# A change to a kernel

A Trainium2 kernel in raw Bass. Each change is traced through the code before it is run; then its result is given, and at the end why.

## The inputs

From the reference program:

~~~python
D_MODEL = 1024
BATCH = 1
SEQ = 256
DEPTH = 2
HEAD_DIM = 64
MIX_WIDTH = D_MODEL
DIFF_WIDTH = MIX_WIDTH // 2
MOBA_WIDTH = MIX_WIDTH - DIFF_WIDTH
DIFF_HEADS = DIFF_WIDTH // (2 * HEAD_DIM)
DIFF_V_DIM = 2 * HEAD_DIM
MOBA_HEADS = MOBA_WIDTH // HEAD_DIM
PROJ_WIDTH = 3 * DIFF_WIDTH + 3 * MOBA_WIDTH
N_BIAS_HEADS = DIFF_HEADS + MOBA_HEADS
D_FF = ((8 * D_MODEL // 3 + 127) // 128) * 128
CONV_WIDTH = 3
DIFF_Q_BLOCK = 128
MOBA_BLOCK = 256
MOBA_TOPK = 3
MOBA_Q_CHUNK = 64
REL_BUCKETS = 32
REL_MAX_EXACT = REL_BUCKETS // 2
REL_MAX_DISTANCE = 1024
NORM_EPS = 1e-6
GRID_W = 64
CTX_LEN = 256
CONV_W = 1024
CONV_K = 3
N_HEADS = 8
N_KV_HEADS = 2
HEAD_DIM_2 = 128
GROUP = N_HEADS // N_KV_HEADS
Q_BLOCK = 128
ROPE_THETA = 10000.0
ROPE_AXIS_DIM = HEAD_DIM_2 // 2
ROPE_PAIRS = ROPE_AXIS_DIM // 2
ATTN_SCALE = HEAD_DIM_2 ** -0.5
GLA_HEADS = 4
GLA_DK = D_MODEL // 2
GLA_DV = D_MODEL
GLA_DKH = GLA_DK // GLA_HEADS
GLA_DVH = GLA_DV // GLA_HEADS
GLA_RANK = 16
def setup_inputs(seed=0):
    out = dict(first_inputs(seed))
    for name, value in second_inputs(seed + 1).items():
        if name != "x":
            out[name + "_2"] = value
    return out
def setup_inputs(seed=0):
    import zlib
    import numpy as np
    out = dict(_drawn_inputs(seed))
    spreads = {}
    factors = {'qk_norm_g': 3.873,
     'diff_subln_g': 4.694,
     'ln_ffn_g': 3.244,
     'conv_b': 3.219,
     'g_post_2': 16.659,
     'q_norm_g_2': 33.803,
     'k_norm_g_2': 30.843,
     'b_decay_fwd_2': 21.482,
     'b_decay_bwd_2': 8.0,
     'gla_norm_g_2': 32.101,
     'b_gate_2': 8.0}
    for name, (base, spread) in spreads.items():
        noise = np.random.default_rng([zlib.crc32(name.encode()), seed]).standard_normal(out[name].shape)
        drawn = base * np.exp(spread * noise) if base else spread * noise
        out[name] = __import__('jax').numpy.asarray(drawn.astype(out[name].dtype))
    for name, factor in factors.items():
        out[name] = (out[name] * factor).astype(out[name].dtype)
    return out
~~~

## The kernel

This version passes the check below. Parts that the changes do not touch are left out, as marked.

~~~python
import concourse.bass as bass
from concourse import mybir
import math
import numpy as np
F32 = mybir.dt.float32
F32R = mybir.dt.float32r
U8 = mybir.dt.uint8
I32 = mybir.dt.int32
ALU = mybir.AluOpType
ACT = mybir.ActivationFunctionType
AX = mybir.AxisListType
ADD, SUB, MUL, MAX, MIN = ALU.add, ALU.subtract, ALU.mult, ALU.max, ALU.min
EPS = 1e-6
BUCKET_STARTS = list(range(17)) + [21, 27, 35, 46, 59, 77, 99, 128, 166, 216]
# ... lines 15 to 17 left out
for _name, _n in (("ln_attn", 16), ("ln_ffn", 16), ("qkg", 8), ("subg", 2), ("cw", 2 * 3 * 44), ("cb", 88),
                  ("c", 16), ("b_ada", 48), ("g_pre", 16), ("g_post", 16), ("cw2", 48), ("glag", 4),
                  ("b_gate", 48)):
    PCOLS[_name] = _at
# ... lines 22 to 27 stand in the diff
LEVELS = (64, 32, 16, 8, 4, 2, 1)
class Engine:
    def __init__(self, name, sem):
        self.name, self.sem, self.count, self.todo, self.seen, self.n = name, sem, 0, [], {}, 0
    def wait(self, *tokens):
        for t in tokens:
            if t is None:
                continue
            sem, value = t
            key = id(sem)
            if self.seen.get(key, 0) < value:
                self.seen[key] = value
                self.todo.append(lambda e, s=sem, v=value: e.wait_ge(s, v))
    def run(self, fn, after=(), inc=True):
        self.wait(*after)
# ... lines 43 to 49 left out
    def last(self):
        return (self.sem, self.count) if self.count else None
class Dma:
    def __init__(self, sem):
        self.sem, self.count = sem, 0
    def start(self, eng, out, in_, after=()):
        eng.wait(*after)
        self.count += 16
        eng.todo.append(lambda e, o=out, i=in_, s=self.sem: e.dma_start(o, i).then_inc(s, 16))
        return (self.sem, self.count)
def V(ap, *dims, off=0):
    return bass.AP(ap.tensor, ap.offset + off, [list(ap.ap[0])] + [list(d) for d in dims])
def program(nc, order, A, sems, sb, banks, out):
    PE, AC, DV, PO, SP = (Engine(n, sems[n]) for n in ("pe", "act", "dve", "pool", "sp"))
    used = []
    MARKS.clear()
    def act(o, i, func, after=(), scale=1.0, bias=None, accum=None):
        kw = {}
        if bias is not None:
            kw["bias"] = bias
        if accum is not None:
            kw["accum_out"] = accum
        return AC.run(lambda e: e.activation(o, i, func, scale=scale, **kw), after)
    def tt(E, o, a, b, op, after=()):
        return E.run(lambda e: e.tensor_tensor(o, a, b, op), after)
    def ts(E, o, a, s1, s2, op0, op1, after=()):
# ... lines 76 to 78 left out
    def stt(o, a, s, b, op0, op1, after=()):
        return DV.run(lambda e: e.scalar_tensor_tensor(out=o, in0=a, scalar=s, in1=b, op0=op0, op1=op1), after)
    def copy(E, o, i, after=()):
        return E.run(lambda e: e.tensor_copy(o, i), after)
    def red(o, i, op, after=(), negate=None):
        return DV.run(lambda e: e.tensor_reduce(out=o, in_=i, axis=AX.X, op=op, negate=negate), after)
    def mm(o, l, r, start, stop, after=(), inc=False):
        PE.n += l.dtype == F32
        return PE.run(lambda e: e.matmul(o, l, r, start=start, stop=stop), after, inc)
    def tp(o, i, ident, after=(), inc=False):
        return PE.run(lambda e: e.transpose(o, i, ident), after, inc)
    def mark(label):
        MARKS.append((label, PE.n))
    def fence():
        return [e.last() for e in (PE, AC, DV, PO)]
# ... lines 94 to 97 left out
        def get(self):
            for _ in self.ids:
                b = self.ids[self.at % len(self.ids)]
                self.at += 1
                if free[b] is not None:
                    toks, free[b] = free[b], None
                    return b, banks[b], toks
            raise AssertionError("every bank of the ring is held")
# ... lines 106 to 114 left out
    def load_upto(n):
        while order is not None and st["load"] <= n and st["load"] < len(order):
# ... lines 117 to 119 left out
            name, idx, cols, kind = order[u]
# ... lines 121 to 165 left out
        _, _, s, q, _ = ready.pop(u)
# ... lines 167 to 189 left out
    def rsqrt(dst, ss, inv, n, after=()):
# ... lines 191 to 201 left out
    def norm_stats(tiles, junk, DG, after):
# ... lines 203 to 205 left out
        for i, t in enumerate(tiles):
# ... lines 207 to 209 left out
            else:
                DV.wait(*after[i], *prev)
# ... lines 212 to 227 left out
    def norm_T(tiles, junk, DG, ring, gain, after, done, side=(), ahead=0):
        side = iter(side)
        dg = norm_stats(tiles, junk, DG, after)
        for _ in range(ahead):
            next(side, None)
        for _ in norm_products(tiles, DG, dg, ring, gain, after, done):
            next(side, None)
        drain(side)
    def gain_mod(l, s, HV, mode, free_):
        MT, GP = sb["MODT"], sb["GP"]
# ... lines 238 to 254 left out
    def group_T(P, col, hi, lo, n0, n1, after, xh=None, xl=None, hdone=None):
# ... lines 256 to 258 left out
        PE.wait(*after)
        hdone = hdone or {}
        for kt in range(8):
            PE.wait(*hdone.get(kt, ()))
# ... lines 263 to 266 left out
    def group_T_half(P, n, hi, lo, after, part, hdone):
        wh, wl = (a.rearrange("p (k c) -> p k c", k=8) for a in (hi, lo))
        PE.wait(*after)
        for kt in range(4 * part, 4 * part + 4):
            PE.wait(*hdone[kt])
# ... lines 272 to 275 left out
    def group_N_gen(name, g, tiles, ring, hdone, res, xh=None, xl=None, by_tile=False):
# ... lines 277 to 279 left out
        def part(i, t, u, hi, lo):
            wh, wl = (a.rearrange("p (k c) -> p k c", k=2) for a in (hi, lo))
            P = got[i][1]
            PE.wait(*got[i][2])
            s = slice(t * 128, (t + 1) * 128)
            for j in range(2):
                kt = 2 * u + j
                PE.wait(*hdone.get(kt, ()))
# ... lines 288 to 291 left out
        if by_tile:
# ... lines 293 to 295 left out
            for i, t in enumerate(tiles):
                for u, (hi, lo, wt) in enumerate(us):
                    PE.wait(*wt)
# ... lines 299 to 304 left out
        for u in range(4):
            hi, lo, wt = get_w(name, g * 4 + u)
            PE.wait(*wt)
# ... lines 308 to 317 left out
        for _ in g:
            pass
    def weave(main, side, ratio=1, steps=None):
        live = True
        acc = 0.0
        n = 0
        while steps is None or n < steps:
            n += 1
            try:
                next(main)
            except StopIteration:
                break
            acc += ratio
            while live and acc >= 1:
                try:
                    acc -= next(side) or 1
                except StopIteration:
                    live = False
        if live and steps is None:
            drain(side)
# ... lines 338 to 340 left out
    low7 = Ring([0, 1, 2, 3, 4, 5, 6])
# ... lines 342 to 346 left out
    mod_done = {0: [], 1: []}
    def ada_steps():
        MT = sb["MODT"]
        for l in range(1):
            for g in range(6):
                b, P, fr = ada_ring.get()
                for u in range(4):
                    w, _, wt = get_w("w_ada", l * 24 + g * 4 + u, kind="raw")
                    PE.wait(t_cs, *fr, *wt)
# ... lines 356 to 370 left out
                if g == 5:
                    k2 = stt(sb["GP"][:, l, :, :], MT[:, l, 8:16, :], 1.0, V(par("g_pre", l * 8, 8), [1, 8], [0, 2]),
# ... lines 373 to 377 left out
    def ada_dve(ring):
        MT, ACC = sb["MODT"], sb["ACC"]
        F = fence()
        acc_free, turn = [F, F], None
        def end(g, toks):
            for s in range(2):
                b, P, fr = ring.get()
                PE.wait(*fr, *toks)
# ... lines 386 to 398 left out
        for g in range(6):
            last = [None, None]
# ... lines 401 to 419 left out
        k2 = stt(sb["GP"][:, 1, :, :], MT[:, 1, 8:16, :], 1.0, V(par("g_pre", 8, 8), [1, 8], [0, 2]), ADD, MUL, [k])
        mod_done[1] = [k, k2]
        yield
    def fill_ada(groups):
        for _ in range(groups):
            for end in ada:
                yield
                if end:
                    break
    BIAS = sb["BIAS"]
    def bias_strips():
        b, P, fr = hi4.get()
        tk = mm(P[0:12, 0:384], sb["RB"][0:32, 0:12], sb["OH"][0:32, 0:384], True, True, fr + [T_bias_in], inc=True)
# ... lines 433 to 443 left out
    QKT, VN, YN, QKN = sb["QKT"], sb["VN"], sb["YN"], sb["QKN"]
    x_done = [[T_x], [T_x]]
    for l in range(2):
# ... lines 447 to 450 left out
        for j in range(2):
            a0 = (l * 4 + 2 * j) * 64
            k1 = tt(DV, sb["LT"][:, 0:64], lr[:, a0:a0 + 64], lr[:, a0 + 64:a0 + 128], MUL, [T_bias_in, T_x, DV.last()])
            k2 = red(sm[:, j:j + 1], sb["LT"][:, 0:64], ADD, [k1])
            k.append(act(sm[:, 2 + j:3 + j], sm[:, j:j + 1], ACT.Exp, [k2]))
        k1 = tt(DV, sm[:, 4:5], sm[:, 3:4], sm[:, 2:3], SUB, k)
# ... lines 457 to 460 left out
        def gain1(name):
            def f(kt, b, P, tk):
                g = par(name, l * 8 + kt)
                a = act(HH[:, kt, 0:256], P[:, 0:256], ACT.Copy, [tk], scale=g)
                d = stt(HL[:, kt, 0:256], P[:, 0:256], g, HH[:, kt, 0:256].bitcast(F32), MUL, SUB, [a])
                let(b, d)
                return [a, d]
            return f
# ... lines 469 to 475 stand in the diff
        mark(f"b1.{l} qkv")
        qk_done, v_done = {}, {}
        pend = None
        FQ = fence()
        def qk_finish(sec, kn):
            for half in range(2):
                b, P, fr = all8.get()
                PE.wait(*fr)
# ... lines 484 to 494 left out
        for sec in range(6):
# ... lines 496 to 512 left out
            for t, (b, P, tk) in enumerate(got):
                k2 = tt(DV, QKN[:, sec % 2, t, :].rearrange("p (h d) -> p h d", d=64),
# ... lines 515 to 522 left out
        FA = fence()
        e_done, e_free, pt_free = {}, [FA] * 4, [FA] * 2
# ... lines 525 to 527 left out
        def scores(u):
# ... lines 529 to 534 left out
            kk = QKT[p0:p0 + 64, fam * 8 + 4 + ft, :]
            PE.wait(*fr, qk_done[(fam * 3, ft // 2)], qk_done[(fam * 3 + 1, ft // 2)])
# ... lines 537 to 572 left out
        def trans(u):
            e = u % 4
            b, P, fr = tp_ring.get()
            PE.wait(*fr, e_done[u])
# ... lines 577 to 584 left out
        def values(u):
# ... lines 586 to 588 left out
            if fam == 0:
                h, dv, per = s // 2, 128, 2
                c0 = h * 128
            else:
                h, dv, per = s, 64, 4
# ... lines 594 to 598 left out
            PE.wait(*fr, pt_done[u], *v_done.values())
# ... lines 600 to 620 left out
        def attn1():
            us = [u for u in range(16)]
            tr_ = [u for u in us if u >= 8 or u % 2 == 1]
            ev = []
            for u in range(20):
                if u < 16:
                    scores(u)
                if 0 <= u - 1 < 16:
                    probs(u - 1)
                if u - 2 in tr_:
                    trans(u - 2)
                if u - 3 in tr_:
# ... lines 633 to 640 stand in the diff
            weave(attn1(), norm_products((2, 3), sb["DG1"], dgc, Ring([7]), gain_mod(0, 1, sb["XN1"], "dve", hvf),
                                         ctx_after, hd2), 0.5)
            norm_prev += [x for v in hvf for x in v]
        mark(f"b1.{l} wout")
        yd = {}
        for kt2 in range(4):
            b, P, fr = all8.get()
            PE.wait(*fr, *y_done)
            for f in range(2):
                for t in range(2):
                    kt = kt2 * 2 + f
                    tk = tp(P[:, (f * 2 + t) * 128:(f * 2 + t + 1) * 128], YN[:, t, kt * 128:(kt + 1) * 128], IDENT,
                            inc=f == 1 and t == 1)
# ... lines 654 to 657 left out
            a = act(oh, Pv, ACT.Copy, [tk, t_cols], scale=g)
            d = stt(ol, Pv, g, oh.bitcast(F32), MUL, SUB, [a])
            let(b, d)
            yd[2 * kt2] = yd[2 * kt2 + 1] = [a, d]
        xd = [[], []]
        for g in range(2):
            for t, (b, P, tk) in enumerate(group_N(f"w_out{l}", g, (0, 1), all8, yd, by_tile=g == 1)):
                xs = sb["XS"][:, t, g * 512:(g + 1) * 512]
                k = tt(DV, xs, P[:, :], xs, ADD, [tk])
                let(b, k)
# ... lines 668 to 674 stand in the diff
        for i in (4, 5, 6, 7):
            free[i] = None
        FF = fence()
# ... lines 678 to 680 left out
        def ff_up(j):
# ... lines 682 to 687 left out
            C = sb["FC"]
# ... lines 689 to 713 left out
        def ff_down(j):
            hi, lo, wt = get_w(f"w_down{l}", j)
            s = j % 3
            PE.wait(*wt, *a_done[j])
            for t in range(2):
                for g in range(2):
                    b, P, fr = accs[t * 2 + g]
                    PE.wait(*fr)
# ... lines 722 to 734 left out
        x_done = [[], []]
        for t in range(2):
            for g in range(2):
                b, P, _ = accs[t * 2 + g]
                xs = sb["XS"][:, t, g * 512:(g + 1) * 512]
                k = tt(DV, xs, P[:, :], xs, ADD, [tk])
                let(b, k)
                x_done[t].append(k)
    mark("b2")
    spill = [Dma(sems["sp0"]), Dma(sems["sp1"])]
    sp_done = [spill[0].start(PO, A["xscr"][0, 0:256, :].rearrange("(t p) d -> p t d", p=128),
                              sb["XS"][:, 0:2, :], x_done[0] + x_done[1])]
    sp_done.append(spill[1].start(PO, A["xscr"][0, 256:512, :].rearrange("(t p) d -> p t d", p=128),
                                  sb["XS"][:, 2:4, :], [T_const]))
    x_done += [[T_const], [T_const]]
    gdma, tdma, wdma, rdma = Dma(sems["gd"]), Dma(sems["td"]), Dma(sems["wd"]), Dma(sems["rdl"])
# ... lines 751 to 771 stand in the diff
        for i in range(2):
            g = sb["GN"][:, i, :]
            t_rope.append(tt(DV, sb["ROPE"][:, i, 0, :, :], sb["ROPE"][:, i, 0, :, :],
                             V(g, [0, 2], [1, 128]), MUL, [tt_, k]))
            for t in range(2):
                for hf in range(2):
# ... lines 778 to 785 stand in the diff
            norm_T((0, 1), sb["JUNK"], sb["DG2"], low7, gain_mod(0, 0, sb["HV"], "act", hvf), [F0] * 2, hd,
                   ada)
        mark(f"b2.{l} gla in")
        F1 = fence()
        GQ, GK, GV = sb["GQ"], sb["GK"], sb["GV"]
        tiles4 = (0, 1, 2, 3)
        hi, lo, wt = get_w(f"wr{l}", 0, cols=256)
        b, P, fr = all8.get()
        wh, wl = (a.rearrange("p (k c) -> p k c", k=8) for a in (hi, lo))
        PE.wait(*wt, *fr)
        for kt in range(8):
            PE.wait(*hd[kt])
# ... lines 798 to 825 left out
        def gla(ring):
            LA, E4, B, TRI = sb["LA"], sb["E4"], sb["BC"], sb["TRI"]
            attT, attX, ST, KE = sb["ATT"], sb["ATX"], sb["ST"], sb["KE"]
            state_done = []
            for s in (1, 0):
                full = s in streams
                F = fence() + sp_done
                got, ks, la = {}, {}, []
                for i in range(5):
                    if i < 4:
                        b, P, fr = ring.get()
                        c = s * 256 + (i // 2) * 128
                        tk = mm(P[:, :], sb["RT"][0:33, c:c + 128], sb["WDEC"][:, (i % 2) * 512:(i % 2 + 1) * 512],
                                True, True, fr + [k_rt, t_wd, k1s], inc=True)
                        got[i] = (b, P, tk)
                    if i >= 1:
                        b, P, tk = got[i - 1]
                        ka = act(E4[:, i - 1, :], P[:, :], ACT.Abs, [tk] + F)
                        kb = ts(DV, LA[:, i - 1, :], P[:, :], 0.0, None, MIN, None, [ka] + F)
                        let(b, kb)
                        ks[i - 1] = (act(E4[:, i - 1, :], E4[:, i - 1, :], ACT.Exp, [ka], scale=-1.0), kb)
                    yield
                for i in range(4):
                    k = act(E4[:, i, :], E4[:, i, :], ACT.Ln, [ks[i][0], t_one], bias=sb["ONE"][:, 0:1])
                    la.append(tt(DV, LA[:, i, :], LA[:, i, :], E4[:, i, :], SUB, [k, ks[i][1]]))
                yield
                bd = []
                for i in range(5):
                    if i < 4:
                        d, hp = i // 2, i % 2
                        b, P, fr = ring.get()
                        PE.wait(*fr, *la)
                        for hh in range(2):
                            h = hp * 2 + hh
                            o = hh * 256
                            sl = slice(h * 128, (h + 1) * 128)
                            if d == 0:
                                mm(P[:, o:o + 256], LA[:, 0, sl], TRI[:, 0:256], True, False)
                                tk = mm(P[:, o + 128:o + 256], LA[:, 2, sl], TRI[:, 0:128], False, True, inc=True)
# ... lines 865 to 868 left out
                    if i >= 1:
                        d, hp = (i - 1) // 2, (i - 1) % 2
                        b, P, tk = got[i - 1]
                        k = act(B[:, d, hp * 2:hp * 2 + 2, :].rearrange("p h n -> p (h n)"), P[:, :], ACT.Copy, [tk] + F)
                        let(b, k)
                        bd.append(k)
                    yield
                q = GQ[:, :, s * 256:(s + 1) * 256]
                kk = GK[:, :, s * 256:(s + 1) * 256]
                sdone = bd + [gk_done, gq_done, gv_done, la[-1]]
                ad = [None, None]
# ... lines 880 to 998 stand in the diff
                        if i < 4:
                            d, hp = i // 2, i % 2
                            M, km = dm[d]
                            b, P, fr = ring.get()
                            PE.wait(*fr, *km)
                            for hh in range(2):
                                for t in range(2):
                                    tk = tp(P[:, (hh * 2 + t) * 128:(hh * 2 + t + 1) * 128],
                                            M[:, hp * 2 + hh, t * 128:(t + 1) * 128], IDENT, inc=hh == 1 and t == 1)
                            k = act(KE[:, i, :, :].rearrange("p a n -> p (a n)"), P[:, :], ACT.Copy,
# ... lines 1009 to 1011 left out
                        if 1 <= i < 5:
                            d, hp = (i - 1) // 2, (i - 1) % 2
                            b, P, fr = ring.get()
                            PE.wait(*fr, got[i - 1])
# ... lines 1016 to 1021 left out
                        if 2 <= i < 6:
                            d, hp = (i - 2) // 2, (i - 2) % 2
# ... lines 1024 to 1031 left out
                for h in range(5):
                    if h < 4:
                        b, P, fr = ring.get()
                        PE.wait(*fr, *ad, *xd_)
                        if s == 0:
                            PE.wait(*state_done, *dm[0][1], *dm[1][1])
# ... lines 1038 to 1060 left out
                for t in range(2):
                    v = V(GV[:, s * 2 + t, 0:1], [256, 4], [1, 256])
                    og_done.append(tt(PO, v, v, V(gs[:, 1, t * 4:t * 4 + 1], [1, 4], [0, 256]), MUL, [k]))
                yield
        og_done = []
        AF = sb["AF"]
        fA = fence()
        wk = {"af": [fA, fA]}
        af_done = []
        ns = 1 if last else 2
        def branch_a(ring):
            for ft in range(8):
                i = ft % 2
                c_sb, u_sb, cv = sb["WA"][:, i, 0, 0:NT], sb["WA"][:, i, 1, 0:NT], sb["WA"][:, i, 2, 0:NT]
                pb = {}
                for nm in ("c", "x", "b", "z"):
                    hi, lo, wt = get_w(f"wa{l}", {"b": 0, "c": 8, "x": 16, "z": 24}[nm] + ft)
                    b, P, fr = ring.get()
                    group_T_half(P, NT, hi, lo, fr + wt, 0, hd)
                    yield
                    tk = group_T_half(P, NT, hi, lo, (), 1, hd)
                    put_w(tk)
                    pb[nm] = (b, P[:, 0:NT], tk)
                    if nm == "c":
                        kc = act(c_sb, pb[nm][1], ACT.Copy, [tk] + wk["af"][i])
# ... lines 1086 to 1112 left out
        def split_ab(kt, v, after, n=NT):
# ... lines 1114 to 1129 left out
        def norm_heads(P, n, i, t, slot, kr):
# ... lines 1131 to 1133 left out
            if t >= 2:
                g = sb["GN"][:, i, :]
                k1 = tt(DV, qn.rearrange("p (h d) -> p h d", d=128), qn.rearrange("p (h d) -> p h d", d=128),
# ... lines 1137 to 1144 left out
            k1 = tt(DV, qn.rearrange("p (h d) -> p h d", d=128), qn.rearrange("p (h d) -> p h d", d=128),
                    V(ro[:, i, 0, t, 0:1], [0, n], [1, 128]), MUL, ks)
            k1 = tt(DV, qn, qn, t2[:, 0:n * 128], ADD, [k1])
# ... lines 1148 to 1152 left out
        def heads(got, keys, g):
# ... lines 1154 to 1163 left out
            for t, (b, P, _) in enumerate(got):
                k0, k1 = norm_heads(P[:, 0:n * 128], n, 1 if keys else 0, t, t, kr)
# ... lines 1166 to 1168 left out
            for h in range(n):
                b, P, fr = lo4.get()
                PE.wait(*fr, *kn)
                for i, t in enumerate(tl):
                    tk = tp(P[:, i * 128:(i + 1) * 128], sb["QNB"][:, t, h * 128:(h + 1) * 128], IDENT,
                            inc=i == len(tl) - 1)
# ... lines 1175 to 1187 left out
        S = sb["S"]
# ... lines 1189 to 1234 left out
        def attn2(ring):
            AE, AP2, AR = sb["AE"], sb["APT"], sb["AR"]
            drain_gen = q_end
            for _ in drain_gen:
                yield
            F4 = fence()
            e_free, p_free = [F4, F4, F4, F4], [F4, F4]
# ... lines 1242 to 1264 left out
            def tr_(j):
# ... lines 1266 to 1269 left out
                PE.wait(*fr, ed[j])
# ... lines 1271 to 1276 left out
            def pv_(j):
# ... lines 1278 to 1283 left out
                PE.wait(*fr, pd[j], *v2_done)
# ... lines 1285 to 1306 left out
        def z_stage(name, value, ring):
            r = {}
            F = fence()
            zb_free = [F, F]
            for ft in range(8):
# ... lines 1312 to 1317 left out
                kt_ = act(z, P[:, 0:NT], ACT.Tanh, [tk] + zb_free[i], scale=0.5)
                kz = stt(z, z, 1.0, P[:, 0:NT], ADD, MUL, [kt_])
# ... lines 1320 to 1322 left out
                yield r
        ab = []
        def val_b(ft, z, kz):
            return stt(z, z, 0.5, QT[:, ft, 0:NT], MUL, MUL, [kz] + o_done)
# ... lines 1327 to 1332 stand in the diff
        def val_c(ft, z, kz):
            b, P, fr = hi4.get()
            PE.wait(*fr, *og_done)
            nt = NT // 128
            for t in range(nt):
                tk = tp(P[:, t * 128:(t + 1) * 128], GV[:, t, ft * 128:(ft + 1) * 128], IDENT, inc=t == nt - 1)
            k = ts(DV, z, z, 0.5, None, MUL, None, [kz])
            k = stt(z, P[:, 0:NT], par("glag", l * 2 + ft % 2), z, MUL, MUL, [tk, k])
# ... lines 1341 to 1386 left out
        x_done = []
        first, dgs = {}, {}
        norm_prev += F6 + [x for v in sd.values() for x in v]
        for g in range(2):
            res, at = [], 0
            for _ in group_N_gen(f"wo2{l}", g, tlist, (lo4, hi4)[g] if nt == 4 else all8, sd, res, ABH, ABL, by_tile=g == 1):
                while at < len(res):
# ... lines 1394 to 1398 left out
                    k2 = copy(DV, sb["XS"][:, i, g * 512:(g + 1) * 512], P[:, :], [k] + F6)
# ... lines 1400 to 1412 left out
        allx = [x for v in x_done for x in v]
        if not last:
            mark("b2.1 norm")
            hd3 = {}
            for s in range(2):
                hvf = [list(norm_prev), list(norm_prev)]
                drain(norm_products((2 * s, 2 * s + 1), sb["DG2"][:, 2 * s:2 * s + 2, :], dgs[s], all8,
                                    gain_mod(1, s, sb["HV" if s == 0 else "HV1"], ("act", "dve")[s], hvf),
                                    x_done[2 * s:2 * s + 2], hd3))
# ... lines 1422 to 1428 stand in the diff
                t_out = odma.start(SP, out[0, t * 128:(t + 1) * 128, :], sb["XS"][:, t, :], x_done[t])
            SP.wait(t_out)
    SP.wait(*sp_done)
    mark("end")
    return used, {"pe": PE, "act": AC, "dve": DV, "pool": PO, "sp": SP}
def build(nc, args, out):
    base = 16512
    class Map:
        def __init__(self):
            self.t = {}
        def put(self, name, off, shape, dt=F32):
            n = int(np.prod(shape[1:])) * (1 if dt == U8 else 4)
            h = nc.alloc_sbuf_tensor_at(name, shape, dt, offset=base + off)
            self.t[name] = h
            return -(-(off + n) // 32) * 32
# ... lines 1444 to 1447 left out
    o = m.put("HTH", o, [128, 8, 512], F32R)
    o = m.put("HTL", o, [128, 8, 512], F32R)
    D = o
# ... lines 1451 to 1457 stand in the diff
    o = m.put("RS", o, [128, 3, 32])
    o = m.put("SS", o, [128, 8])
    o = m.put("GSS", o, [128, 2, 16])
# ... lines 1461 to 1465 left out
    o = m.put("ROPE", o, [128, 2, 2, 2, 128])
    o = m.put("GN", o, [128, 2, 128])
    C = o
    q = m.put("XS", C, [128, 4, 1024])
    m.put("QT", C, [128, 8, 512])
# ... lines 1471 to 1477 stand in the diff
    m.put("VV", q + 4096, [128, 4, 256])
    m.put("BC", q, [128, 2, 4, 256])
    g = q + 8192
# ... lines 1481 to 1495 left out
    m.put("DG2", n, [128, 4, 128])
    z = m.put("ATT", Z, [128, 8, 128])
    z = m.put("ATX", z, [128, 8, 128])
    z = m.put("ST", z, [128, 2, 4, 256])
    z = m.put("RT", z, [33, 512])
    z = m.put("SQ2", z, [128, 256])
# ... lines 1502 to 1510 stand in the diff
    m.t["end2"] = max(e, zw + 4096)
    qq = m.put("QNB", v, [128, 4, 512])
    m.put("QT2", v + 8192, [128, 512])
    m.put("SQ3", v + 10240, [128, 512])
    p = m.put("YN", C + 16384, [128, 2, 1024])
    p = m.put("QKN", p, [128, 2, 2, 512])
    p = m.put("VN", p, [128, 2, 1024])
# ... lines 1518 to 1524 stand in the diff
    p = m.put("DG1", p, [128, 2, 128])
    p = m.put("SQ", p, [128, 2, 512])
    p = m.put("AROW1", p, [2, 512])
# ... lines 1528 to 1543 left out
    sb = m.t
    names = ["pe", "act", "dve", "pool", "sp"] + [f"raw{i}" for i in range(5)] + \
        ["ada0", "ada1", "ada2", "cst", "cst2", "bias",  "xs", "sp0", "sp1", "gd", "td", "wd", "rdl", "out"]
    sems = {n: nc.alloc_semaphore("s_" + n) for n in names}
    banks = [nc.alloc_psum_tensor(f"pb{i}", [128, 512], F32) for i in range(8)]
    order, _ = program(nc, None, args, sems, sb, banks, out)
    _, E = program(nc, order, args, sems, sb, banks, out)
    print({k: len(e.todo) for k, e in E.items()})
    with nc.Block() as block:
        @block.sync
        def _(eng):
# ... lines 1555 to 1557 left out
        def _(eng):
# ... lines 1559 to 1561 left out
        def _(eng):
# ... lines 1563 to 1565 left out
        def _(eng):
            for f in E["pool"].todo:
                f(eng)
        @block.tensor
        def _(eng):
            for f in E["pe"].todo:
                f(eng)
def shape_constants():
    ident = np.eye(128, dtype=np.float32)
# ... lines 1575 to 1584 stand in the diff
    for i in range(256):
        onehot[bucket[255 - i], i] = 1.0
    maskrow = np.zeros((12, 384), np.float32)
    maskrow[:, 256:] = -1e30
    pos = np.arange(256)
    fr = (10000.0 ** (-np.arange(32, dtype=np.float32) * 2.0 / 64)).astype(np.float32)
# ... lines 1591 to 1594 left out
    rope = np.stack([Ct, St]).reshape(2, 2, 128, 128).transpose(2, 0, 1, 3).astype(np.float32)
    return dict(ident=ident, tri=tri, mask=mask, onehot=onehot, maskrow=maskrow, rope=np.ascontiguousarray(rope))
def lay_out(inp):
# ... lines 1598 to 1625 left out
    wdec = np.zeros((2, 33, 1024), np.float32)
# ... lines 1627 to 1644 left out
def kernel(**inputs):
# ... lines 1646 to 1649 left out
    for name, a in lay_out(inputs).items():
        a = np.ascontiguousarray(a)
        arrays["in_" + name] = a
        args[name] = nc.dram_tensor("in_" + name, a.shape, mybir.dt.from_np(a.dtype), kind="ExternalInput").ap()
    args["rscr"] = nc.dram_tensor("rscr", (12, 128, 384), F32, kind="Internal").ap()
    args["xscr"] = nc.dram_tensor("xscr", (1, 512, 1024), F32, kind="Internal").ap()
# ... lines 1656 to 1659 left out
~~~

## The check

Each version is built for the chip and then run in the instruction-level simulator with its race detector on. The run must end, and the outputs must be finite and agree with the reference within bounds. A version can fail by a data race, a semaphore race, a deadlock, NaN or inf, wrong values, a read of memory that it has not written, or a refusal by the build. The simulator fills memory that was never written with NaN and refuses most reads of bytes that still belong to an earlier tile.

## Change 1, to the kernel above

~~~diff
--- before.py
+++ after.py
@@ -22,6 +22,8 @@
     _at += _n
 NPAR = _at
 MARKS = []
+GA = [(2, 5, 2, 1, 2), (1, 3, 1, 0, 0)]
+IC = 4
 RA = [2.0, 1.8]
 BO = [(3, 4, 3), (6, 4, 4)]
 RB = [(2, 2, 2.8, 4), (1.4, 1, 1.2, 2.6)]
@@ -469,7 +471,7 @@
         mark(f"b1.{l} norm")
         hd = {}
         norm_T((0, 1), sb["XN1"], sb["DG1"], low7, gain1("ln_attn"), x_done, hd,
-               fill_ada(2), 5)
+               fill_ada(GA[l][0]), GA[l][1])
         if l == 0:
             t_bias = bias_strips()
             t_mask = copy(DV, sb["MASK"][:, :], sb["MASKF"][:, :], [T_const])
@@ -633,8 +635,9 @@
                     values(u - 3)
                 yield
         if l == 0:
-            weave(attn1(), fill_ada(1), 0.4)
+            weave(attn1(), fill_ada(GA[l][2]), 0.4)
         else:
+            assert mod_done[0]
             ctx_after = [[T_const]] * 2
             dgc = norm_stats((2, 3), sb["XN1"], sb["DG1"], ctx_after)
             hvf = [list(norm_prev), list(norm_prev)]
@@ -668,7 +671,7 @@
                 xd[t].append(k)
         mark(f"b1.{l} norm2")
         hd = {}
-        norm_T((0, 1), sb["XN1"], sb["DG1"], low7, gain1("ln_ffn"), xd, hd, fill_ada(1), 2)
+        norm_T((0, 1), sb["XN1"], sb["DG1"], low7, gain1("ln_ffn"), xd, hd, fill_ada(GA[l][3]), GA[l][4])
         mark(f"b1.{l} ffn")
         up_ring = Ring([0, 1, 2, 3])
         accs = [(i, banks[i], free[i]) for i in (4, 5, 6, 7)]
@@ -751,21 +754,12 @@
     odma = Dma(sems["out"])
     MT, GP = sb["MODT"], sb["GP"]
     ASC = 128 ** -0.5
-    for l in range(2):
-        last = l == 1
-        NT = 256 if last else 512
-        streams = (0,) if last else (1, 0)
-        if l == 0:
-            mark("b2.0 norm")
-        if l:
-            hd = hd3
-        F0 = [x for v in x_done for x in v] if l else fence()
+    def tables(l, F0):
         tabs = []
         for i, nm in enumerate(("q", "k")):
-            tabs.append(tdma.start(PO, sb["GN"][:, i, :], V(A["qkn"][l * 2 + i:l * 2 + i + 1, :], [1, 128])
-                                   if False else bass.AP(A["qkn"].tensor, A["qkn"].offset + (l * 2 + i) * 128,
+            tabs.append(tdma.start(AC, sb["GN"][:, i, :], bass.AP(A["qkn"].tensor, A["qkn"].offset + (l * 2 + i) * 128,
                                                          [[0, 128], [1, 128]]), F0))
-            tabs.append(tdma.start(PO, sb["ROPE"][:, i, :, :, :], A["rope"], F0))
+            tabs.append(tdma.start(AC, sb["ROPE"][:, i, :, :, :], A["rope"], F0))
         tt_ = tabs[-1]
         k = ts(DV, sb["GN"][:, 0, :], sb["GN"][:, 0, :], ASC, None, MUL, None, [tt_])
         t_rope = []
@@ -778,8 +772,20 @@
                     o = V(sb["ROPE"][:, i, 1, t, hf * 32:hf * 32 + 1], [64, 2], [1, 32])
                     t_rope.append(tt(DV, o, o, V(sb["GN"][:, i, (1 - hf) * 32:(1 - hf) * 32 + 1], [64, 2], [1, 32]),
                                      MUL, [tt_, k]))
-        t_wd = wdma.start(PO, sb["WDEC"][:, :], A["wdec"][l, :, :], F0)
+        return t_rope
+    for l in range(2):
+        last = l == 1
+        NT = 256 if last else 512
+        streams = (0,) if last else (1, 0)
         if l == 0:
+            mark("b2.0 norm")
+        if l:
+            hd = hd3
+            t_rope = t_rope_next
+        F0 = [x for v in x_done for x in v] if l else fence()
+        t_wd = wdma.start(AC, sb["WDEC"][:, :], A["wdec"][l, :, :], F0)
+        if l == 0:
+            t_rope = tables(0, F0)
             hd = hd2
             norm_prev += F0
             hvf = [F0, F0]
@@ -880,119 +886,105 @@
                 xd_ = []
                 items = []
                 if full:
-                    items = [("diag", hp, 0) for hp in range(2)]
-                    items += [("level", d, h) for d in range(2) for h in LEVELS]
-                    items += [("cross", d, 128) for d in range(2)]
-                items += [("edge", d, 0) for d in range(2)]
+                    items = [("diag", hp) for hp in range(2)] + [("level", h) for h in LEVELS] + [("level", 128)]
+                items += [("edge", d) for d in range(2)]
                 n = len(items)
-                slot, mslot, c = {}, {}, 0
-                MBS = [sb[f"MB{i}"][:, :, :] for i in range(3)]
-                for j, it in enumerate(items):
-                    if it[0] != "diag":
-                        slot[j], mslot[j] = c % 2, c % 3
-                        c += 1
+                BUF = [sb[f"BUF{i}"][:, :, :] for i in range(5)]
+                buf_free = [list(F) for _ in range(5)]
+                bufs, c = {}, 4 * full
+                for j, (kind, _) in enumerate(items):
+                    w = {"diag": 0, "level": 2, "edge": 1}[kind]
+                    bufs[j] = [(c + i) % 5 for i in range(w)]
+                    c += w
                 e_done, m_done, c_done = {}, {}, {}
-                m_free = [list(F), list(F), list(F)]
-                e_free = [list(F), list(F)]
-                def views(h):
+                def decay(j):
+                    kind, h = items[j]
+                    if kind == "diag":
+                        return
+                    after = sdone + [x for i in bufs[j] for x in buf_free[i]]
+                    if kind == "edge":
+                        E, bv = BUF[bufs[j][0]], B[:, h, :, :]
+                        if s == 0:
+                            e_done[j] = [act(E, bv, ACT.Exp, after)]
+                        else:
+                            end = V(bv, [256, 4], [0, 256], off=255 if h == 0 else 0)
+                            k1 = tt(DV, E, end, bv, SUB, after)
+                            e_done[j] = [act(E, E, ACT.Exp, [k1])]
+                        return
+                    K, Q = (BUF[i] for i in bufs[j])
                     nb = 1024 // (2 * h)
                     up = lambda a: V(a, [2 * h, nb], [1, h], off=h)
                     dn = lambda a: V(a, [2 * h, nb], [1, h])
-                    per = lambda a, st_, off: V(a, [st_, 4], [2 * h, 128 // h], [1, h], off=off)
-                    return nb, up, dn, per
-                def decay(j):
-                    kind, d, h = items[j]
+                    b0, b1 = B[:, 0, :, :], B[:, 1, :, :]
+                    ref0 = V(b0, [2 * h, nb], [0, h], off=h - 1)
+                    ref1 = V(b1, [2 * h, nb], [0, h], off=h)
+                    tt(DV, dn(K), ref0, dn(b0), SUB, after)
+                    k1 = tt(DV, up(K), ref1, up(b1), SUB)
+                    tt(DV, up(Q), up(b0), ref0, SUB)
+                    k2 = tt(DV, dn(Q), dn(b1), ref1, SUB)
+                    e_done[j] = [act(K, K, ACT.Exp, [k1]), act(Q, Q, ACT.Exp, [k2])]
+                def scale(j):
+                    kind, h = items[j]
                     if kind == "diag":
                         return
-                    i = slot[j]
-                    E, bv = sb["EB"][:, i, :, :], B[:, d, :, :]
                     if kind == "edge":
-                        if s == 0:
-                            e_done[j] = act(E, bv, ACT.Exp, e_free[i] + sdone)
-                        else:
-                            end = V(bv, [256, 4], [0, 256], off=255 if d == 0 else 0)
-                            k1 = tt(DV, E, end, bv, SUB, e_free[i] + sdone)
-                            e_done[j] = act(E, E, ACT.Exp, [k1])
+                        E = BUF[bufs[j][0]]
+                        m_done[j] = [tt(DV, E, q if s == 0 else kk, E, MUL, e_done[j] + sdone)]
                         return
-                    nb, up, dn, per = views(h)
-                    ref = V(bv, [2 * h, nb], [0, h], off=h - 1 if d == 0 else h)
-                    hi_, lo_ = (up, dn) if d == 0 else (dn, up)
-                    k1 = tt(DV, hi_(E), hi_(bv), ref, SUB, e_free[i] + sdone)
-                    k2 = tt(DV, lo_(E), ref, lo_(bv), SUB)
-                    e_done[j] = act(E, E, ACT.Exp, [k2] + sdone)
-                def scale(j):
-                    kind, d, h = items[j]
-                    if kind == "diag":
-                        return
-                    i = slot[j]
-                    E, M = sb["EB"][:, i, :, :], MBS[mslot[j]]
-                    if kind == "edge":
-                        k = tt(DV, M, q if s == 0 else kk, E, MUL, [e_done[j]] + m_free[mslot[j]] + sdone)
-                        m_done[j] = e_free[i] = [k]
-                        return
-                    nb, up, dn, per = views(h)
-                    qo, ko = (h, 0) if d == 0 else (0, h)
-                    k1 = tt(PO if h >= 4 else DV, per(M, 256, qo), per(q, 512, qo), per(E, 256, qo), MUL,
-                            [e_done[j]] + m_free[mslot[j]] + sdone)
-                    k2 = tt(DV, per(M, 256, ko), per(kk, 512, ko), per(E, 256, ko), MUL,
-                            [e_done[j]] + m_free[mslot[j]] + sdone)
-                    m_done[j] = e_free[i] = [k1, k2]
+                    K, Q = (BUF[i] for i in bufs[j])
+                    k1 = tt(DV, K, kk, K, MUL, [e_done[j][0]] + sdone)
+                    k2 = tt(PO, Q, q, Q, MUL, [e_done[j][1]] + sdone)
+                    m_done[j] = [k1, k2]
                 def product(j):
-                    kind, d, h = items[j]
+                    kind, h = items[j]
                     if kind == "edge":
                         return
                     r = []
-                    if kind == "cross":
+                    for hp in ((h,) if kind == "diag" else range(2)):
                         b, P, fr = ring.get()
-                        PE.wait(*fr, *m_done[j])
-                        M = MBS[mslot[j]]
+                        PE.wait(*fr, *(sdone if kind == "diag" else m_done[j]))
                         for x in range(4):
-                            kp = M[:, x, 0:128] if d == 0 else M[:, x, 128:256]
-                            qp = M[:, x, 128:256] if d == 0 else M[:, x, 0:128]
-                            tk = mm(P[:, x * 128:(x + 1) * 128], kp, qp, True, True, inc=x == 3)
-                        r.append((b, P, tk, 0))
-                    else:
-                        for hp in ((d,) if kind == "diag" else range(2)):
-                            b, P, fr = ring.get()
-                            PE.wait(*fr, *(sdone if kind == "diag" else m_done[j]))
-                            for x in range(4):
-                                hd_, sl = hp * 2 + x // 2, slice((x % 2) * 128, (x % 2 + 1) * 128)
-                                if kind == "diag":
-                                    l_, r_ = kk[:, hd_, sl], q[:, hd_, sl]
-                                else:
-                                    l_ = r_ = MBS[mslot[j]][:, hd_, sl]
-                                tk = mm(P[:, x * 128:(x + 1) * 128], l_, r_, True, True, inc=x == 3)
-                            r.append((b, P, tk, hp))
-                    if kind != "diag":
-                        m_free[mslot[j]] = [tk]
+                            o = P[:, x * 128:(x + 1) * 128]
+                            hd_, t = hp * 2 + x // 2, x % 2
+                            sl = slice(t * 128, t * 128 + 128)
+                            if kind == "diag":
+                                l_, r_ = kk[:, hd_, sl], q[:, hd_, sl]
+                            elif h < 128:
+                                l_, r_ = BUF[bufs[j][0]][:, hd_, sl], BUF[bufs[j][1]][:, hd_, sl]
+                            else:
+                                ks_, qs_ = slice(hp * 128, hp * 128 + 128), slice((1 - hp) * 128, (2 - hp) * 128)
+                                l_, r_ = BUF[bufs[j][0]][:, x, ks_], BUF[bufs[j][1]][:, x, qs_]
+                            tk = mm(o, l_, r_, True, True, inc=x == 3)
+                        r.append((b, P, tk, hp))
+                    for i in bufs[j]:
+                        buf_free[i] = [tk]
                     c_done[j] = r
                 def keep(j):
-                    kind, d, h = items[j]
+                    kind, h = items[j]
                     for b, P, tk, hp in c_done.get(j, ()):
                         P4 = P[:, :].rearrange("p (a n) -> p a n", a=4)
                         o = attT[:, hp * 4:hp * 4 + 4, :]
                         if kind == "diag":
                             k = ad[hp] = stt(o, P4, 2.0, V(sb["IDENT"][:, 0:1], [0, 4], [1, 128]), MUL, MUL, [tk] + F)
-                        elif kind == "level":
-                            m0 = (d * 7 + LEVELS.index(h)) * 128
-                            mk = V(sb["MASK"][:, m0:m0 + 1], [0, 4], [1, 128])
+                        elif h < 128:
+                            mk = V(sb["MASK"][:, LEVELS.index(h) * 128:LEVELS.index(h) * 128 + 1], [0, 4], [1, 128])
                             k = ad[hp] = DV.run(lambda e, o=o, mk=mk, P4=P4: e.copy_predicated(o, mk, P4),
                                                 [tk, ad[hp], t_mask])
                         else:
-                            k = act(attX[:, d * 4:d * 4 + 4, :], P4, ACT.Copy, [tk] + F)
+                            k = act(attX[:, hp * 4:hp * 4 + 4, :], P4, ACT.Copy, [tk] + F)
                             xd_.append(k)
                         let(b, k)
-                for j in range(n + 4):
+                for j in range(n + 3):
                     if j < n:
                         decay(j)
-                    if 0 <= j - 4 < n:
-                        keep(j - 4)
                     if 0 <= j - 3 < n:
-                        product(j - 3)
+                        keep(j - 3)
+                    if 0 <= j - 2 < n:
+                        product(j - 2)
                     if 0 <= j - 1 < n:
                         scale(j - 1)
-                    yield 2
-                dm = [(MBS[mslot[n - 2 + d]], m_done[n - 2 + d]) for d in range(2)]
+                    yield IC
+                dm = [(BUF[bufs[n - 2 + d][0]], m_done[n - 2 + d]) for d in range(2)]
                 if s == 1:
                     got = {}
                     for i in range(7):
@@ -1327,6 +1319,8 @@
         mark(f"b2.{l} zb")
         for ab in z_stage(f"wzb{l}", val_b, lo4):
             pass
+        if not last:
+            t_rope_next = tables(1, fence())
         mark(f"b2.{l} outB")
         more = iter(()) if last else ada_dve(hi4)
         weave(branch_out(1, lo4, ab), more, 1, 17)
@@ -1422,7 +1416,7 @@
         if not last:
             sp_done = []
             for s in range(2):
-                sp_done.append(spill[s].start(PO, A["xscr"][0, s * 256:(s + 1) * 256, :].rearrange("(t p) d -> p t d", p=128),
+                sp_done.append(spill[s].start(AC, A["xscr"][0, s * 256:(s + 1) * 256, :].rearrange("(t p) d -> p t d", p=128),
                                               sb["XS"][:, 2 * s:2 * s + 2, :], allx + [xr]))
         else:
             for t in range(2):
@@ -1451,7 +1445,7 @@
     o = m.put("IDENT", D, [128, 128])
     o = m.put("PAR", o, [128, NPAR])
     o = m.put("TRI", o, [128, 384])
-    o = m.put("MASK", o, [128, 14 * 128], U8)
+    o = m.put("MASK", o, [128, 7 * 128], U8)
     o = m.put("MODT", o, [128, 2, 24, 2])
     o = m.put("GP", o, [128, 2, 8, 2])
     o = m.put("CS", o, [128, 2, 16])
@@ -1471,7 +1465,6 @@
     m.put("ARAW", C, [128, 3, 1024])
     m.put("LA", C, [128, 4, 512])
     m.put("E4", C + 8192, [128, 4, 512])
-    m.put("EB", C + 8192, [128, 2, 4, 256])
     m.put("KE", C + 8192, [128, 4, 4, 128])
     m.put("KT", q, [128, 2, 512])
     m.put("ACC", q, [128, 2, 2, 512])
@@ -1502,9 +1495,9 @@
     z = m.put("WA", z, [128, 2, 3, 512])
     zmax = z
     zw = m.put("WDEC", z, [33, 1024])
-    m.put("MB2", zw, [128, 4, 256])
-    m.put("MB0", C, [128, 4, 256])
-    m.put("MB1", C + 4096, [128, 4, 256])
+    for i in range(4):
+        m.put(f"BUF{i}", C + 4096 * i, [128, 4, 256])
+    m.put("BUF4", zw, [128, 4, 256])
     m.put("ABH", Z, [128, 8, 512], F32R)
     e = m.put("ABL", Z + 16384, [128, 8, 512], F32R)
     e = m.put("ZB", e, [128, 2, 512])
@@ -1518,7 +1511,7 @@
     qkt_at = p
     p = m.put("QKT", p, [128, 16, 256])
     p = m.put("BIAS", p, [128, 12, 384])
-    m.put("MASKF", p, [128, 14 * 128])
+    m.put("MASKF", p, [128, 7 * 128])
     p = m.put("E3", p, [128, 4, 384])
     p = m.put("PT3", p, [128, 2, 384])
     p = m.put("XN1", p, [128, 2, 1024])
@@ -1575,10 +1568,8 @@
     s, t = np.arange(128)[:, None], np.arange(128)[None, :]
     tri = np.concatenate([(s <= t), np.ones((128, 128)), (s >= t)], axis=1).astype(np.float32) / np.float32(16)
     masks = []
-    for d in range(2):
-        for h in LEVELS:
-            a, b = (s, t) if d == 0 else (t, s)
-            masks.append((a // (2 * h) == b // (2 * h)) & (a % (2 * h) < h) & (b % (2 * h) >= h))
+    for h in LEVELS:
+        masks.append((s // (2 * h) == t // (2 * h)) & (s // h != t // h))
     mask = np.concatenate(masks, axis=1).astype(np.float32)
     bucket = np.searchsorted(np.array(BUCKET_STARTS), np.arange(256), side="right") - 1
     onehot = np.zeros((32, 384), np.float32)
~~~

### Trace

1. Hunks in order.
 - `GA`, `IC` are new constants.
 - `fill_ada` counts change to GA values at the block-1 norm, `attn1` weave and norm2 sites, with an added `assert mod_done[0]`.
 - `tables(l, F0)` becomes a function. GN/ROPE and WDEC loads move from the Pool queue to the Activation queue, and layer 1's tables load early, after `z_stage` b.
 - The gated-attention level loop is rewritten: MASK has 7 levels, EB and MB0..2 give way to BUF0..4, both directions share a product, and the pipeline is one trip shorter.
 - The spill DMA moves to the Activation queue.
 - MASK/MASKF shrink, the BUF map is added, and the masks become symmetric.

2. Group counts. Layer 0 formerly took 2+1+1 and layer 1 took 2, in all 6. Now layer 0 takes 2+2+1 = 5 and layer 1's norm takes 1, in all 6; norm2 of layer 1 takes 0. The `g == 5` step fills `mod_done[0]` before layer 1's `weave`, if `norm_T` drains its side as its last printed line `drain(side)` says. The assert holds.

3. Tables. Do four DMAs on one semaphore leave a partial wait? `tt_ = tabs[-1]` carries the full sum (64, then 128), and no later DMA of that stream is in flight when it is waited on, so the sum can be met only by all four landing. The DMA skill page warns against waiting for less than the full count; the full count is what is used. `tables(1, fence())` waits on the last PE, ACT, DVE and Pool tokens, so earlier readers of GN and ROPE in layer 0 are complete, and `z_stage` b follows the attention. `t_rope_next` is set when `not last` and read at l = 1. This closes. An Activation-issued plain load without a cast is a legal HWDGE transfer.

4. Mathematics of the merged level. K's lower half holds `ref0 - b0`, its upper half `ref1 - b1`. Q's upper half holds `b0 - ref0`, its lower half `b1 - ref1`. The old code gave direction 0 `hi_ = up` with b minus ref and direction 1 `hi_ = dn` with b minus ref, at offsets h-1 and h. The same terms appear. A source in the lower half meets a target in the upper half with direction 0's pair, and the reverse with direction 1's. The mask `s // (2h) == t // (2h)` with `s // h != t // h` is the union of the two old masks. At h = 128, hp = 0 takes K columns 0:128 and Q columns 128:256, hp = 1 the reverse, into `attX[:, hp*4...]`, as the old `cross` did with d. Values agree.

5. Addresses of the buffers. BUF0 and BUF1 lie on LA (C to C+8192), BUF2 and BUF3 on E4 and KE (C+8192 to C+16384). `zw` is the return of `put`, the end of WDEC, so BUF4 lies after WDEC and does not destroy it. `sdone` holds `bd`, whose copies follow the last matmuls reading LA, so LA is finished before the first decay.

6. Edge slots. With full = 1, c starts at 4. Eight levels take 16 slots, so the edges have c = 20 and 21, slots 0 and 1. With full = 0 they are 0 and 1 as well. KE's writes over BUF2 and BUF3 therefore miss `dm`. The copies into KE wait for a transpose token issued after all products, and matmuls finish in program order by the TensorE skill page. KE closes.

7. Slot reuse among levels. Is each reuse ordered behind the PE read of the former holder? Assignments with full = 1 (items 0 and 1 are diag, w = 0):
 - j = 2: c = 4, slots [4, 0], so K = BUF4, Q = BUF0.
 - j = 3: c = 6, slots [1, 2].
 - j = 4: c = 8, slots [3, 4], so Q = BUF4.
 - j = 5: c = 10, slots [0, 1].
 - j = 9: c = 18, slots [3, 4].
 BUF4 is reused at distance 2 (2, then 4); BUF0 is reused at distance 3 (2, then 5), and BUF1 at distance 2 (3, then 5).

8. Trip order by hand. Each trip emits `decay(j)`, `keep(j - 3)`, `product(j - 2)`, `scale(j - 1)`.
 - Trip 2: decay(2) writes BUF4 and BUF0; product(0); scale(1).
 - Trip 3: decay(3); keep(0); product(1); scale(2), with K on DVE and Q on Pool.
 - Trip 4: decay(4) first, then keep(1), product(2), scale(3).
 `buf_free[i] = [tk]` is set only inside `product`. When decay(4) is emitted, product(2) has not been, so `buf_free[4]` is still `list(F)`. Its `after` is then `sdone` and F, all older than the loop.

9. What follows on the engines. decay(4) runs `tt(DV, up(Q), up(b0), ref0, SUB)` and `tt(DV, dn(Q), dn(b1), ref1, SUB)` into BUF4, then Activation runs Exp on it. product(2) runs on PE with `l_ = BUF[bufs[2][0]]` = BUF4, after `PE.wait(*fr, *m_done[2])`, tokens from DVE and Pool of trip 3. Does something else hold DVE back? Between scale(2) and decay(4) the DVE queue has nothing waiting on product(2); keep(0) of trip 3 waits only on product(0), and keep(2) is emitted in trip 5. The other direction has no wait either: PE waits for scale(2), not for or against decay(4). So PE reads of BUF4 and DVE/ACT writes of BUF4 are unordered.

10. Could the helper insert a wait? `run(fn, after)` receives only a closure and tokens, and its printed first line is `self.wait(*after)`. Lines 43 to 49 are left out, but the function has no view of operand memory.

11. Middle and last trips. decay(5) writes BUF0 and BUF1: BUF0's product(2) was emitted in trip 4, so that one is waited on, but BUF1's product(3) comes later in trip 5. decay(9) writes BUF4 while item 7 (c = 14, slots [4, 0]) has product(7) emitted later in trip 9. Edge 1 (j = 11, slot 1) follows item 8 (c = 16, slots [1, 2]) at distance 3 and is covered. The fault thus recurs at each level pair. The old code had three M slots, with keep and product later, but its scale carried `m_free`; that cover went with the removed lines and `buf_free` does not replace it for distance 2.

12. Remaining. The Pool multiply `tt(PO, Q, q, Q, MUL)` has SBUF operands only, which is legal. MASKF's load is in left-out lines, but the input shrinks with the map. The spill on the Activation queue still waits on `allx` and `xr`.

13. Weighing. The missing edge is in the dependency graph on every schedule, at the first full stream of layer 0. If the overwrite falls before the read, values would be wrong too, but the race is met first. Forecast: the race detector reports PE's read of BUF4 in product(2) against DVE's write in decay(4).

Verdict before the run: it fails with a data race (chance of passing: 4 in 100).

### Result

The version failed with a data race.

~~~text
RaceCondition: Single-core race (core 0)
WRITE(BUF4_107) without proper synchronization with prior op READ(BUF4_107) which is PE instruction #4486, but this WRITE is only synchronized with PE instructions through #4485.
Prior Instruction I-16003 :  PE Matmult wait:S[s_pool]>=131 out=[dt.float32@pb7_set:[[512, 128], [1, 128]]] in=[dt.float32@BUF0_103_set:[[1024, 128], [1, 128]], dt.float32@BUF4_107_set:[[1024, 128], [1, 128]]] start_tensor_calc=True stop_tensor_calc=True tile_size=(128, 128) tile_position=(0, 0) 
Current Instruction I-7163 : DVE TensorTensor out=[dt.float32@BUF4_107_set+16:[[1024, 128], [32, 32], [1, 16]]] in=[dt.float32@BC_80_set+16:[[2048, 128], [32, 32], [1, 16]], dt.float32@BC_80_set+15:[[2048, 128], [32, 32], [0, 16]]] op=AluOpType.subtract  update:S[s_dve]++1
~~~

## Trying a fix

Step 9 found this. PE #4486 is the BUF4 stationary read in product(2). DVE I-7163, synchronized only through #4485, is the 16-wide Q subtraction in decay(4). Emitting product(j - 2) before decay(j) gives every distance-2 reuse its `buf_free` token; distance 1 never occurs.

~~~diff
--- before.py
+++ after.py
@@ -976,10 +976,10 @@
                         let(b, k)
                 for j in range(n + 3):
-                    if j < n:
-                        decay(j)
                     if 0 <= j - 3 < n:
                         keep(j - 3)
                     if 0 <= j - 2 < n:
                         product(j - 2)
+                    if j < n:
+                        decay(j)
                     if 0 <= j - 1 < n:
                         scale(j - 1)
~~~

Decay(4) now waits for product(2), decay(5) for product(3), and decay(9) for product(7). Every wait still names a token emitted earlier, so no cycle arises. Keep still frees its banks before product takes new ones, and no space is added. Edges keep slots 0 and 1, released by products 7 and 8. The main risk is a second fault in the moved loads or left-out lines that the early race hid. A pass is likely. Chance of passing: 86 in 100.

The patched version stopped with an error in the simulator.

~~~text
RuntimeError: Attempt to update semaphore #117 s_sp0 but it's being used by a software dma
~~~

### A second try, on top of the first

The BUF4 race is gone, and a fault that it hid now shows; the first cause holds. Semaphore #117 `s_sp0` belongs to `spill[0]`. Its first use, after mark "b2", is `spill[0].start(PO, ...)`, a software DMA. At the end of layer 0 the change issues `spill[s].start(AC, ...)`, and s = 0 makes a hardware DMA update the same semaphore. `spill[1]` on `sp1` has the same mix. The spill line that the change moved from `PO` to `AC` set this off, since the first pair stayed on Pool. In this kernel each semaphore must keep one kind of DMA. Restoring `PO` on that line cures both and matches the issuer in the passing kernel. `tdma` and `wdma` now start only on `AC` in the printed code, and keep it.

~~~diff
--- before.py
+++ after.py
@@ -1417,5 +1417,5 @@
             sp_done = []
             for s in range(2):
-                sp_done.append(spill[s].start(AC, A["xscr"][0, s * 256:(s + 1) * 256, :].rearrange("(t p) d -> p t d", p=128),
+                sp_done.append(spill[s].start(PO, A["xscr"][0, s * 256:(s + 1) * 256, :].rearrange("(t p) d -> p t d", p=128),
                                               sb["XS"][:, 2 * s:2 * s + 2, :], allx + [xr]))
         else:
~~~

Both uses of sp0 and of sp1 are now software DMAs, as in the passing kernel, with the same `allx + [xr]` waits. Counts still run 16 then 32 on each, and no space changes. Pool's extra waits name tokens already emitted, so they close no cycle. The run has got through layer 0's level loop and early tables. What remains is layer 1, where the edge-only path, the WDEC load and final values are untested. A pass is likely. Chance of passing: 90 in 100.

The patched version passed the check.

The pass confirms both patches together, in the simulator only, since the patched version was not run on a chip. The patch cures both faults. From item 4 on, each level decay now follows `keep(j - 3)` on the DVE queue and waits for `product(j - 2)`, which is already emitted; items 2 and 3 are the first users of their slots and wait for no product of the loop. The later spill goes back to Pool, a small part of the change. Issuing the first pair on `AC` instead might keep that part.

## Why change 1 failed

The deciding rule is the code's own: a token can be waited on only once it is emitted, so a slot's last reader must be emitted before the next writer's list is built. The old kernel's separate EB and MB slots were covered by `e_free` and `m_free`, each set before the slot's next write was emitted. The Trainium skill's page "Trainium Architecture — The Big Picture" says that engines run in parallel and that unsynchronised access to one memory is a real hazard, so a chip could compute with overwritten operands (not run).

The second fault has another rule, which the simulator's message gives: it refuses an update from elsewhere to a semaphore that a software DMA uses. By the skill's DMA page, a DMA issued from the GpSimd queue is software-generated and one issued from ACT is hardware-generated. Before the change both uses of each spill semaphore were on `PO`.

The trace in hindsight. The forecast was right, by the real cause. Steps 7 to 9 decided it: slots [4, 0] for item 2 and [3, 4] for item 4, with `decay(4)` emitted ahead of `product(2)`. The recount agrees, and distance-two reuse recurs for items 4 to 9.

Step 12 looked at the waits of the moved spill and not at its semaphore, which the first pair had already used from Pool; the first try's run showed this second fault. Step 10 rested on the left-out lines of `run`, and step 2 on those of `ada_steps` after `if g == 5:`, where the filling of `mod_done[0]` is not printed; the results bear both out. Step 13's "first full stream of layer 0" is likely, since the message names neither layer nor stream.

The patched version leaves the named assert, the early `tables(1, fence())`, the merged masks and the KE overlay as the change made them, and it passed, so those doubts are settled for the simulator.

To carry over. When operands move into a rotating set of buffers, compare the reuse distance with the emission order: the last reader of a slot must be emitted before the next writer builds its wait list, and the list must hold that reader's token unless another wait already orders the two. When a DMA moves to another queue, check every other use of its semaphore as well.
